# A change to a kernel

A Trainium2 kernel in Tile. Each change is traced through the code before it is run; then its result is given, and at the end why.

## The inputs

From the reference program:

~~~python
D_MODEL = 1024
BATCH = 1
SEQ = 512
DEPTH = 2
RW_HEADS = 8
RW_HEAD_DIM = 64
RW_WIDTH = RW_HEADS * RW_HEAD_DIM
RW_DECAY_RANK = 64
RW_ICLR_RANK = 64
RW_GATE_RANK = 128
RW_COLS = 3 * RW_WIDTH + RW_DECAY_RANK + RW_ICLR_RANK + RW_GATE_RANK
RW_GN_EPS = 64e-5
RET_HEADS = 4
RET_QK_DIM = 64
RET_V_DIM = 128
RET_QK_WIDTH = RET_HEADS * RET_QK_DIM
RET_V_WIDTH = RET_HEADS * RET_V_DIM
RET_COLS = 2 * RET_QK_WIDTH + 2 * RET_V_WIDTH
RET_CHUNK = 128
ROPE_BASE = 10000.0
SG_GROUPS = 4
SG_CHUNK = 128
SG_WIDTH = 512
SG_GROUP_DIM = SG_WIDTH // SG_GROUPS
SG_COLS = 2 * SG_WIDTH
N_BRANCH = 3
BRANCH_WIDTH = 512
GATE_COLS = N_BRANCH * D_MODEL
IN_COLS = RW_COLS + RET_COLS + SG_COLS + GATE_COLS
D_FF = 2816
CONV_WIDTH = 3
EPS = 1e-6
kernel_name = "hybrid_rwkv7_retention_sgu_gated_merge"
~~~

The reference program's inputs, by name, type and shape:

~~~text
x: float32 [1, 512, 1024]
norm1_g: float32 [2, 1024]
w_in: float32 [2, 1024, 7424]
rw_mu: float32 [2, 1792]
rw_w0: float32 [2, 512]
rw_w_up: float32 [2, 64, 512]
rw_a0: float32 [2, 512]
rw_a_up: float32 [2, 64, 512]
rw_g_up: float32 [2, 128, 512]
rw_k_k: float32 [2, 512]
rw_k_a: float32 [2, 512]
rw_r_k: float32 [2, 8, 64]
rw_lnx_g: float32 [2, 8, 64]
rw_lnx_b: float32 [2, 8, 64]
sg_ln_g: float32 [2, 512]
sg_ln_b: float32 [2, 512]
sg_w_s: float32 [2, 4, 128, 128]
sg_b: float32 [2, 4, 128]
w_branch: float32 [2, 3, 512, 1024]
w_out: float32 [2, 1024, 1024]
norm2_g: float32 [2, 1024]
ffn_w_up: float32 [2, 1024, 5632]
ffn_conv_w: float32 [2, 3, 5632]
ffn_conv_b: float32 [2, 5632]
ffn_w_down: float32 [2, 2816, 1024]
final_g: float32 [1024]
~~~

## The kernel

This version passes the check below. Parts that the changes do not touch are left out, as marked.

~~~python
import math
from contextlib import ExitStack, nullcontext, suppress
import numpy as np
import concourse.bass as bass
from concourse import mybir
F32 = mybir.dt.float32
F32R = mybir.dt.float32r
AF = mybir.ActivationFunctionType
ALU = mybir.AluOpType
AX = mybir.AxisListType
ADD, SUB, MUL, POW, MAX = ALU.add, ALU.subtract, ALU.mult, ALU.pow, ALU.max
L = 2
D = 1024
S = 512
NC = 4
NFF = 22
DFF = 2816
RWC, RETC, SGC = 1792, 1536, 1024
NU, NR, NFP = 31, 16, 39
FILL = (16, 2, 2)
NRAW = 3
AHEAD = {None: 2, "r": 3, "f": 3, "u": 5}
EXP_HALF = math.exp(-0.5)
PC = {}
_o = 0
for _n, _w in (("n1", 8), ("mu", 14), ("kk", 4), ("ka", 4), ("a0", 4), ("w0", 4), ("rk", 4), ("lg", 4), ("lb", 4),
               ("n2", 8), ("cw0", 44), ("cw1", 44), ("cw2", 44), ("cb", 44), ("fg", 8)):
    PC[_n] = _o
    _o += _w
NPC = _o
CC = {}
_o = 0
for _n, _w in (("ident", 128), ("le", 128), ("bones", 128), ("ones", 1), ("bones2", 2), ("rmask", 512), ("kdec", 4), ("rdec", 2), ("mhalf", 32)):
    CC[_n] = _o
    _o += _w
NCC = _o
class Emit:
    def __init__(self, ctx, tc, a, plan=None):
# ... lines 39 to 42 left out
        tp = lambda n, b, **k: ctx.enter_context(tc.tile_pool(name=n, bufs=b, **k))
        self.cp = tp("cp", 1)
        self.wp = tp("wp", 2)
        self.up = tp("up", NU)
        self.rg = tp("rg", NR)
        self.sp = tp("sp", 2)
        self.pa = tp("pa", 4, space=bass.MemoryType.PSUM)
        self.ps = tp("ps", 4, space=bass.MemoryType.PSUM)
        self.dp = tp("dp", 1, space=bass.MemoryType.DRAM)
        self.cnt = 0
    def nm(self, s):
        self.cnt += 1
        return f"{s}_{self.cnt}"
    def u(self, shape=(128, 512), dt=F32, n="u"):
        return self.up.tile(list(shape), dt, name=self.nm(n), tag="u")
    def acc(self, shape=(128, 512)):
        return self.pa.tile(list(shape), F32, name=self.nm("acc"), tag="acc")
    def sm(self, shape=(128, 512)):
        return self.ps.tile(list(shape), F32, name=self.nm("sm"), tag="sm")
    def small(self, shape, n="s", bufs=None):
        kw = {} if bufs is None else {"bufs": bufs}
        return self.sp.tile(list(shape), F32, name=self.nm(n), tag=n, **kw)
    def rw(self, shape, n, bufs):
        return self.rwp.tile(list(shape), F32, name=self.nm(n), tag=n, bufs=bufs)
    def r(self, shape=(128, 512), dt=F32, n="r"):
        return self.rg.tile(list(shape), dt, name=self.nm(n), tag="r")
    def unit(self, name, l, i, c0, n=512):
        at = len(self.used)
        self.used.append((name, l, i, c0, n, self.pool))
        if self.plan is None:
            self.load(self.used[at])
            self.part(self.used[at])
            return self.parts.pop()
        assert self.plan[at] == self.used[at]
        while self.npart < len(self.plan):
            u = self.plan[self.npart]
            if self.npart > at and (self.npart - at > AHEAD[u[5]] or u[5] == "f" and self.fp is None):
                break
            while self.nraw < min(self.npart + NRAW, len(self.plan)):
                self.load(self.plan[self.nraw])
            self.part(u)
        return self.parts.pop(0)
    def load(self, u):
        name, l, i, c0, n, _ = u
        raw = self.wp.tile([128, 512], F32, name=self.nm("wr"), tag="wr", bufs=NRAW)
        with self.tc.high_priority():
            self.nc.sync.dma_start(raw[:, :n], self.a[name][l, i][:, c0:c0 + n])
        self.raws.append(raw)
        self.nraw += 1
    def part(self, u):
        raw, n, pool = self.raws.pop(0), u[4], u[5]
        if pool is None:
            hi, lo = [self.wp.tile([128, 512], F32R, name=self.nm(t), tag=t, bufs=3) for t in ("wh", "wl")]
        else:
            hi, lo = [{"f": self.f, "r": self.r, "u": self.u}[pool](dt=F32R, n=t) for t in ("sh", "sl")]
        with self.tc.high_priority() if pool is None else nullcontext():
            self.nc.scalar.copy(hi[:, :n], raw[:, :n])
            self.nc.vector.tensor_tensor(lo[:, :n], raw[:, :n], hi[:, :n], op=SUB)
        self.parts.append((hi, lo))
        self.npart += 1
    def split(self, src, al=None):
        al = al or self.u
        hi, lo = al(dt=F32R, n="hi"), al(dt=F32R, n="lo")
        self.nc.scalar.copy(hi, src)
        self.nc.vector.tensor_tensor(lo, src, hi, op=SUB)
        return hi, lo
    def mm3(self, ps, w, x, start, stop):
        (wh, wl), (xh, xl) = w, x
        mm = self.nc.tensor.matmul
        mm(ps, wh, xl, start=start, stop=False)
        mm(ps, wh, xh, start=False, stop=False)
        mm(ps, wl, xh, start=False, stop=stop)
    def matF(self, ps, w, xs):
        for _ in self.matFg(ps, w, xs):
            pass
    def matFg(self, ps, w, xs):
        K = len(xs)
        for k0 in range(0, K, 4):
            nk = min(4, K - k0)
            hi, lo = self.unit(*w[:3], w[3] + k0 * 128, nk * 128)
            for j in range(nk):
                k = k0 + j
                sl = slice(j * 128, j * 128 + 128)
                self.mm3(ps, (hi[:, sl], lo[:, sl]), xs[k], k == 0, k == K - 1)
            yield
    def colF(self, l, idx):
        ps = self.acc()
        self.matF(ps, ("wall", l, idx, 0), self.h)
        return ps
    def supK(self, l, idx):
        pss = [self.acc() for _ in range(NC)]
        for k in range(8):
            w = self.unit("wall", l, idx + k // 2, k % 2 * 512)
            xh, xl = self.h[k]
            for c in range(NC):
                cs = slice(c * 128, c * 128 + 128)
                self.mm3(pss[c], (xh[:, cs], xl[:, cs]), w, k == 0, k == 7)
            yield
        return pss
    def supT(self, l, idx):
        w = [self.unit("wall", l, idx + k // 2, k % 2 * 512) for k in range(8)]
        for c in range(NC):
            ps = self.acc()
            for k in range(8):
                (wh, wl), (xh, xl) = w[k], self.h[k]
                xh, xl = xh[:, c * 128:c * 128 + 128], xl[:, c * 128:c * 128 + 128]
                self.mm3(ps, (xh, xl), (wh, wl), k == 0, k == 7)
            yield c, ps
    def norm_z(self, st, xj, gname):
        g = self.p(gname, len(st["z"]))
        hi, lo = self.u(dt=F32R, n="hi"), self.u(dt=F32R, n="lo")
        self.nc.scalar.activation(hi, xj, AF.Copy, scale=g)
        self.nc.vector.scalar_tensor_tensor(lo, xj, g, hi, op0=MUL, op1=SUB)
        st["z"].append((hi, lo))
    def norm_sq(self, st, xj):
        sq = self.u(n="sq")
        self.nc.scalar.activation(sq, xj, AF.Square)
        if st["acc"] is not None:
            self.nc.vector.tensor_tensor(sq, st["acc"], sq, op=ADD)
        st["acc"] = sq
    def norm_new(self):
        return {"z": [], "acc": None}
    def norm_stats(self, st):
        nc = self.nc
        pt = self.sm((128, 4))
        for c in range(NC):
            nc.tensor.matmul(pt[:, c:c + 1], st["acc"][:, c * 128:c * 128 + 128], self.c("ones")[:, 0:1], start=True, stop=True)
        ms = self.small((128, 4), "ms")
        nc.vector.tensor_scalar(ms, pt, 1.0 / D, 1e-6, op0=MUL, op1=ADD)
        self.rsT = self.small((128, 4), "rs")
        nc.gpsimd.tensor_tensor(self.rsT, ms, self.c("mhalf")[:, 0:4], op=POW)
    def norm_rows(self):
        pb = self.sm()
        for c in range(NC):
            self.nc.tensor.transpose(pb[:, c * 128:c * 128 + 128], self.rsT[:, c:c + 1].to_broadcast([128, 128]), self.c("ident"))
        self.rsF = self.small((128, 512), "rsF", bufs=1)
        self.nc.scalar.copy(self.rsF, pb)
    def firstF(self, l, ids, st):
        self.h = st["z"]
        pss = [self.acc() for _ in ids]
        gs = [self.matFg(ps, ("wall", l, i, 0), self.h) for ps, i in zip(pss, ids)]
        for n in range(2):
            for i, g in enumerate(gs):
                next(g)
                if n == 1 and i == 0:
                    self.norm_stats(st)
        self.norm_rows()
        return pss
    def c(self, n):
        i = list(CC).index(n)
        end = list(CC.values())[i + 1] if i + 1 < len(CC) else NCC
        return self.con[:, CC[n]:end]
    def p(self, n, j):
        return self.pc[:, PC[n] + j:PC[n] + j + 1]
    def run(self):
        nc, tc, a, V = self.nc, self.tc, self.a, self.nc.vector
        self.con = self.cp.tile([128, NCC], F32, name="con")
        self.rst = self.cp.tile([128, 512], F32, name="rst")
        self.bonesR = self.cp.tile([128, 128], F32R, name="bonesR")
        V.memset(self.rst, 1.0)
        wu = self.acc()
        for i in range(8):
            nc.tensor.matmul(wu[:, 0:256], self.rst[:, 0:128], self.rst[:, 256:512], start=True, stop=True)
        self.load_pc(0)
        st = self.norm_new()
        xs = [self.u(n="x") for _ in range(8)]
        with tc.high_priority():
            for j in range(8):
                (nc.sync if j == 0 else nc.gpsimd if j % 2 else nc.scalar).dma_start(xs[j], a["xT"][:, j, :])
        for j in range(8):
            self.norm_z(st, xs[j], "n1")
# ... lines 214 to 217 left out
        for l in range(L):
# ... lines 219 to 224 left out
            if l == L - 1:
                self.finish(l, act, x, st["acc"])
            self.rp.__exit__(None, None, None)
            self.fp = None
    def load_pc(self, l):
        self.pc = self.sp.tile([128, NPC], F32, name=self.nm("pc"), tag="pc")
        with self.tc.high_priority():
            self.nc.scalar.dma_start(self.pc, self.a["pcols"][l])
    def mixer(self, l, nst):
        self.pool = None
        with self.tc.tile_pool(name=f"rw{l}", bufs=1) as rp:
            self.rwp = rp
            self.filler = self.fillers(l)
            st = self.rwkv(l, nst)
        for _ in self.filler:
            pass
        self.rp = self.tc.tile_pool(name=f"ff{l}", bufs=NFP)
        self.fp = self.rp.__enter__()
        self.pool = "f"
        sg, out = self.sgu_v(l), self.rwkv_out(l, *st)
        for step in (sg, sg, out, sg, out, sg, out, out):
            next(step)
        yrw = self.yrw
        self.ret_heads()
        mg = []
        self.pool = "r"
        for c in range(NC):
            self.ret_chunk(c)
            self.merge(l, 0, yrw, mg, range(2 * c, 2 * c + 2))
        yret = self.ret_out()
        ysg = self.sgu_u(l)
        out = []
        for m in range(8):
            self.merge(l, 1, yret, mg, [m])
            out += self.merge(l, 2, ysg, mg, [m])
        return out
    def fillers(self, l):
        yield from self.gates(l)
        yield from self.ret_proj(l)
    def gates(self, l):
        self.gd = {}
        for br in range(3):
            for m in range(8):
                pg = self.acc()
                yield from self.matFg(pg, ("wall", l, 34 + br * 8 + m, 0), self.h)
                t = self.u(n="gth")
                self.nc.vector.tensor_tensor(t, pg, self.rsF, op=MUL)
                self.nc.scalar.activation(t, t, AF.Tanh, scale=0.5)
                d = self.dp.tile([128, 512], F32, name=self.nm("gd"))
                self.nc.scalar.dma_start(d, t)
                self.gd[br, m] = d
    def fill(self, n):
        for _ in range(n):
            next(self.filler, None)
    def f(self, shape=(128, 512), dt=F32, n="a"):
        return self.fp.tile(list(shape), dt, name=self.nm(n), tag="a")
    def rwkv(self, l, nst):
        nc, V, A, a = self.nc, self.nc.vector, self.nc.scalar, self.a
        T, P = nc.tensor, nc.gpsimd
        q8 = lambda t: t.rearrange("p (c t) -> p c t", t=64)
# ... lines 285 to 297 left out
        nc.scalar.dma_start(wua, a["wua"][l])
        Wh, Wl = self.split(wua)
        ready = dict(zip((12, 4, 0), self.firstF(l, (12, 4, 0), nst)))
        def col(m):
            ps = ready.pop(m) if m in ready else self.colF(l, m)
            p = self.r(n="rwp")
            V.tensor_tensor(p, ps, self.rsF, op=MUL)
            t = self.r(n="rwc")
            A.activation(t, p, AF.Identity, scale=omu[:, m:m + 1])
            V.scalar_tensor_tensor(t[:, 1:], p[:, :511], self.p("mu", m), t[:, 1:], op0=MUL, op1=ADD)
            return t
        wa = col(12)
        A.activation(wa[0:64, :], wa[0:64, :], AF.Tanh)
        Xh, Xl = self.split(wa)
        GB = self.rwp.tile([128, 32, 128], F32, name=self.nm("GB"))
        F = self.rwp.tile([128, 4, 8], F32, name=self.nm("F"))
        ub = self.rwp.tile([128, 4, 2, 64], F32, name=self.nm("UB"))
# ... lines 315 to 318 left out
        def cols3(m):
            kc.append(col(4 + m))
            rc.append(col(m))
            Vf.append(col(8 + m))
        def prep(m):
# ... lines 324 to 339 left out
            for i in range(4):
                T.matmul(pn[:, i, :], kkn[:, i * 128:i * 128 + 128], self.c("bones2"), start=True, stop=True)
            V.tensor_scalar(nw[:, m], pn, 1e-24, None, op0=MAX)
            A.activation(ld, pL, AF.Tanh, scale=0.5, bias=haw[:, 4 + m:5 + m])
            V.tensor_scalar(ld, ld, -0.5 * EXP_HALF, -0.5 * EXP_HALF, op0=MUL, op1=ADD)
            V.tensor_tensor_scan(ci, self.rst, ld, 0.0, op0=MUL, op1=ADD)
            V.tensor_tensor(cx[:, :, 1:65], q8(ci), q8(ci)[:, :, 31:32].to_broadcast([128, 8, 64]), op=SUB)
            V.tensor_scalar(cx[:, :, 0:1], q8(ci)[:, :, 31:32], -1.0, None, op0=MUL)
            Eout = ci
# ... lines 349 to 368 left out
            for g in range(2):
                pgs = [self.sm((128, 4, 128)) for _ in range(2)]
                for j in range(4):
                    c = 4 * g + j
                    for h in range(2):
                        T.matmul(pgs[h][:, j, :], bk[hv[h], c, :, :].rearrange("p a t -> p (a t)"), ag[hv[h], h, c, :], start=True, stop=True)
                for h in range(2):
                    o = 1 - h
# ... lines 377 to 381 left out
            d = bk[:, 0:7].rearrange("p c a t -> p c (a t)")
            P.tensor_tensor(d, d, f.unsqueeze(2).to_broadcast([128, 7, 128]), op=MUL)
            V.scalar_tensor_tensor(kp, r, self.p("rk", m), kp, op0=MUL, op1=MUL)
            kh, kl = self.split(kp, self.r)
            pbn = self.sm()
            T.matmul(pbn, self.bonesR, kl, start=True, stop=False)
            T.matmul(pbn, self.bonesR, kh, start=False, stop=True)
            V.tensor_tensor(kp, v, pbn, op=MUL)
            AG.append(ag); BK.append(bk); bv.append(kp)
# ... lines 391 to 403 left out
        V.tensor_scalar(gd, gd, 0.5, 0.5, op0=MUL, op1=ADD)
# ... lines 405 to 410 left out
        def vpair(c):
            pv = self.sm((128, 4, 128))
            for m in range(4):
                T.transpose(pv[:, m, :], Vf[m][:, c * 64:c * 64 + 128], self.c("ident"))
            wp = self.rw((128, 2, 4, 2, 64), "cs", 3)
            for i in range(2):
                W[c + i] = wp[:, i]
                for h in range(2):
                    A.copy(W[c + i][hv[1 - h], :, h, :], pv[hv[i], :, 64 * h:64 * h + 64])
# ... lines 420 to 422 left out
        for c in range(8):
# ... lines 424 to 438 left out
            for o, i in ((px, 0), (py, 64)):
                for m in range(4):
                    for h in range(2):
                        T.matmul(o[hv[h], m, :], AG[m][:, h, c, i:i + 64], w[:, m, h, :], start=m == 0, stop=i == 0, skip_group_check=True)
            A.copy(ub[hv[0], :, 0, :], px[hv[0]])
            V.tensor_copy(ub[hv[1], :, 1, :], px[hv[1]])
            self.fill(FILL[2])
            pu = self.sm((128, 2, 4, 64))
            for m in range(4):
                for h in range(2):
                    T.matmul(pu[hv[h], 0, m, :], GB[:, 8 * m + c, 0:64], ub[:, m, h, :], start=m == 0, stop=True, skip_group_check=True)
            A.copy(w[hv[0], :, 0, :], pu[hv[0], 0])
            V.tensor_copy(w[hv[1], :, 1, :], pu[hv[1], 0])
# ... lines 452 to 454 left out
            if c < 7:
                for m in range(4):
                    for h in range(2):
                        T.matmul(pu[hv[h], 1, m, :], bt[:, m, hv[h]], w[:, m, h, :], start=False, stop=True, skip_group_check=True)
                wn = W[c + 1]
                for h in range(2):
                    d = wn[hv[h], :, h, :]
                    if c == 0:
                        V.tensor_copy(d, pu[hv[h], 1])
                    else:
                        V.tensor_tensor(d, pu[hv[h], 1], fS[hv[h]], op=ADD)
                if c < 6:
                    fS = self.rw((128, 4, 64), "fS", 2)
                    for h in range(2):
                        P.tensor_tensor(fS[hv[h]], wn[hv[h], :, h, :], F[hv[h], :, c + 1:c + 2].to_broadcast([64, 4, 64]), op=MUL)
            for m in range(4):
                for h in range(2):
                    T.matmul(py[hv[h], m, :], GB[:, 8 * m + c, 64:128], ub[:, m, h, :], start=False, stop=True, skip_group_check=True)
            yr = hv[c % 2]
            for h in range(2):
# ... lines 475 to 479 left out
            V.tensor_reduce(s1, h8(y), axis=AX.X, op=ADD)
            V.tensor_scalar(s1, s1, 1.0 / 64, None, op0=MUL)
            V.tensor_tensor(h8(y), h8(y), s1.unsqueeze(2).to_broadcast([128, 8, 64]), op=SUB)
            sq = self.r(n="ysq")
            A.activation(sq, y, AF.Square)
            s2 = self.small((128, 8), "s2")
            V.tensor_reduce(s2, h8(sq), axis=AX.X, op=ADD)
            V.tensor_scalar(s2, s2, 1.0 / 64, 64e-5, op0=MUL, op1=ADD)
            rs = self.small((128, 8), "rs8")
            nc.gpsimd.tensor_tensor(rs, s2, self.c("mhalf")[:, 0:8], op=POW)
            V.tensor_tensor(h8(y), h8(y), rs.unsqueeze(2).to_broadcast([128, 8, 64]), op=MUL)
            yT.append(y)
        return yT, bv, gd
    def rwkv_out(self, l, yT, bv, gd):
        nc, V, A, T, a = self.nc, self.nc.vector, self.nc.scalar, self.nc.tensor, self.a
        gup = self.f()
        nc.scalar.dma_start(gup, a["gup"][l])
        gw, gx = self.split(gup, self.f), self.split(gd, self.f)
        self.yrw = []
        for m in range(4):
            ms = slice(m * 128, m * 128 + 128)
            pt = self.sm()
            for c in range(NC):
                T.transpose(pt[:, c * 128:c * 128 + 128], yT[c][:, ms], self.c("ident"))
            t = self.f(n="yF")
            A.activation(t, pt, AF.Identity, scale=self.p("lg", m), bias=self.p("lb", m))
            V.tensor_tensor(t, t, bv[m], op=ADD)
            pg = self.sm()
            self.mm3(pg, (gw[0][:, ms], gw[1][:, ms]), gx, True, True)
            V.tensor_tensor(t, t, pg, op=MUL)
            self.yrw.append(self.split(t, self.f))
            yield
    def solve(self, G, n2):
        V, A, T = self.nc.vector, self.nc.scalar, self.nc.tensor
        flat = lambda t: t.rearrange("p t s -> p (t s)")
        grp = [slice(32 * i, 32 * i + 32) for i in range(4)]
        def diag(d):
            for i, R in enumerate(grp):
                g = G[R, :, 32 * (i % 2):32 * (i % 2) + 32]
                o, s = (d[R], g) if d is GD else (g, d[R])
                if i < 2:
                    A.copy(o, s)
                else:
                    self.nc.gpsimd.tensor_copy(o, s)
        GD = self.rw((128, 32, 32), "cs", 3)
        diag(GD)
        NS = self.rw((128, 32, 32), "cs", 3)
        TS = self.rw((128, 32, 32), "cs", 3)
        TMP = self.rwp.tile([128, 288], F32, name=self.nm("TMP"))
        V.memset(TS, 0.0)
        V.memset(flat(TS)[:, 0:1024:33], 1.0)
        V.transpose(NS, GD.rearrange("p u t -> p t u"))
        nu = TMP[:, 256:288]
        V.transpose(nu, n2)
        V.tensor_tensor(NS, NS, nu.unsqueeze(1).to_broadcast([128, 32, 32]), op=MUL)
        for k in range(31):
            r, c = 31 - k, k + 1
            tmp = TMP[:, :r * c].rearrange("p (r c) -> p r c", c=c)
            V.tensor_tensor(tmp, NS[:, k + 1:, k:k + 1].to_broadcast([128, r, c]),
                            TS[:, k:k + 1, :c].to_broadcast([128, r, c]), op=MUL)
            V.tensor_tensor(TS[:, k + 1:, :c], TS[:, k + 1:, :c], tmp, op=ADD)
        V.tensor_tensor(TS, TS, nu.unsqueeze(2).to_broadcast([128, 32, 32]), op=MUL)
        TD = self.rw((128, 32, 32), "cs", 3)
        V.transpose(TD.rearrange("p u s -> p s u"), TS.rearrange("p t s -> p s t"))
        TT = self.rw((128, 32, 32), "cs", 3)
        V.transpose(TT.rearrange("p u t -> p t u"), TS)
        diag(TT)
        lo = [slice(64 * h, 64 * h + 32) for h in range(2)]
        hi = [slice(64 * h + 32, 64 * h + 64) for h in range(2)]
        self.fill(FILL[0])
        for g in range(2):
            self.fill(FILL[1])
            us = range(16 * g, 16 * g + 16)
            zs = self.r((128, 16, 32), n="zs")
            z = [self.sm((128, 16, 32)) for _ in range(2)]
            for i, u in enumerate(us):
                for h in range(2):
                    T.matmul(z[h][hi[h], i, :], G[lo[h], u, 32:64], TD[lo[h], u, :], start=True, stop=True)
            for h in range(2):
                A.copy(zs[hi[h]], z[h][hi[h]])
            pt = [self.sm((128, 16, 32)) for _ in range(2)]
            for i, u in enumerate(us):
                for h in range(2):
                    T.matmul(pt[h][lo[h], i, :], zs[hi[h], i, :], TT[hi[h], u, :], start=True, stop=True)
            for h in range(2):
                A.copy(G[lo[h], 16 * g:16 * g + 16, 32:64], pt[h][lo[h]])
    def ret_proj(self, l):
        nc, V, A, a = self.nc, self.nc.vector, self.nc.scalar, self.a
        pss = yield from self.supK(l, 14)
        self.ro, self.kd, self.vt, self.yg, self.R = [], [], [], [], None
        for c, ps in enumerate(pss):
            if c % 2 == 0:
                tab = [self.u((128, 2, 256), n="tab") for _ in range(2)]
                for i in range(2):
                    nc.scalar.dma_start(tab[i], a["rot"][:, i, c:c + 2, :])
                kd2 = self.u((128, 2, 256), n="kd")
            s = self.u(n="qs")
            A.activation(s, ps, AF.Identity, scale=self.rsT[:, c:c + 1])
            src = s.rearrange("p (h e d) -> p h e d", e=2, d=32)
            Cc, Ss = [t[:, c % 2, :].rearrange("p (h d) -> p h d", d=32) for t in tab]
            o = self.u(n="ro")
            ov = o.rearrange("p (h e d) -> p h e d", e=2, d=32)
            b = self.u((128, 8, 2, 32), n="rb_")
            V.tensor_tensor(ov, src, Cc.unsqueeze(2).to_broadcast([128, 8, 2, 32]), op=MUL)
            V.tensor_tensor(b[:, :, 0, :], src[:, :, 1, :], Ss, op=MUL)
            V.tensor_tensor(b[:, :, 1, :], src[:, :, 0, :], Ss, op=MUL)
            V.tensor_tensor(ov[:, :, 0, :], ov[:, :, 0, :], b[:, :, 0, :], op=SUB)
            V.tensor_tensor(ov[:, :, 1, :], ov[:, :, 1, :], b[:, :, 1, :], op=ADD)
            self.ro.append(o)
            V.tensor_tensor(kd2[:, c % 2, :].rearrange("p (h d) -> p h d", d=64), o[:, 256:512].rearrange("p (h d) -> p h d", d=64),
                            self.c("kdec").unsqueeze(2).to_broadcast([128, 4, 64]), op=MUL)
            self.kd.append(kd2[:, c % 2, :])
        pss = yield from self.supK(l, 18)
        for c, ps in enumerate(pss):
            t = self.u(n="vt")
            A.activation(t, ps, AF.Identity, scale=self.rsT[:, c:c + 1])
            self.vt.append(t)
        pss = yield from self.supK(l, 22)
        for c, ps in enumerate(pss):
            g, th = self.u(n="sgg"), self.u(n="sth")
            A.activation(g, ps, AF.Identity, scale=self.rsT[:, c:c + 1])
            A.activation(th, g, AF.Tanh, scale=0.5)
            V.scalar_tensor_tensor(g, th, 1.0, g, op0=ADD, op1=MUL)
            self.yg.append(g)
    def ret_heads(self):
        A, V, T = self.nc.scalar, self.nc.vector, self.nc.tensor
        self.qB, self.kF = [], []
        for j in range(2):
            row = [self.r((128, 2, 2, 128), n="qB") for _ in range(2)]
            for q in row:
                for h in range(2):
                    self.nc.gpsimd.memset(q[64 * h:64 * h + 64, :, 1 - h, :], 0.0)
            self.qB.append(row)
        for j in range(4):
            pt = self.sm((128, 4, 128))
            for c in range(NC):
                T.transpose(pt[:, c, :], self.ro[c][:, j * 128:j * 128 + 128], self.c("ident"))
            if j < 2:
                for i in range(2):
                    for h in range(2):
                        hs = slice(64 * h, 64 * h + 64)
                        (A.copy if h else V.tensor_copy)(self.qB[j][i][hs, :, h, :], pt[hs, 2 * i:2 * i + 2, :])
            else:
                t = self.r((128, 4, 128), n="kF")
                A.copy(t, pt)
                self.kF.append(t)
    def ret_chunk(self, c):
        nc, V, A, T = self.nc, self.nc.vector, self.nc.scalar, self.nc.tensor
        R, v, g = self.R, self.vt[c], self.yg[c]
        q = [self.qB[j][c // 2][:, c % 2] for j in range(2)]
        scs = []
        for j in range(2):
            pS = self.sm((128, 2, 128))
            T.matmul(pS, self.kF[j][:, c, :], q[j], start=True, stop=True)
            sc = self.u((128, 2, 128), n="sc")
            V.tensor_tensor(sc, pS, self.c("rmask")[:, 256 * j:256 * j + 256].rearrange("p (h i) -> p h i", i=128), op=MUL)
            scs.append(sc)
        for j in range(2):
            pO = self.sm((128, 2, 128))
            if c > 0:
                for h in range(2):
                    T.matmul(pO[:, h, :], q[j][:, h, :], R[:, j, :], start=h == 0, stop=False, skip_group_check=True)
            for h in range(2):
                hs = slice((2 * j + h) * 128, (2 * j + h) * 128 + 128)
                T.matmul(pO[:, h, :], scs[j][:, h, :], v[:, hs], start=c == h == 0, stop=True, skip_group_check=True)
            y = self.u((128, 2, 128), n="ry")
            A.copy(y, pO)
            sq = self.u((128, 2, 128), n="rsq")
            A.activation(sq, y, AF.Square)
            ss = self.small((128, 2), "rss")
            V.tensor_reduce(ss, sq, axis=AX.X, op=ADD)
            V.tensor_scalar(ss, ss, 4.0 / 128, 4e-6, op0=MUL, op1=ADD)
            rr = self.small((128, 2), "rrr")
            nc.gpsimd.tensor_tensor(rr, ss, self.c("mhalf")[:, 0:2], op=POW)
            for h in range(2):
                o = g[:, (2 * j + h) * 128:(2 * j + h) * 128 + 128]
                V.scalar_tensor_tensor(o, y[:, h, :], rr[:, h:h + 1], o, op0=MUL, op1=MUL)
        if c < NC - 1:
            pk = self.sm((128, 2, 128))
            for h in range(4):
                hs = slice(64 * (h % 2), 64 * (h % 2) + 64)
                T.matmul(pk[hs, h // 2, :], self.kd[c][:, h * 64:h * 64 + 64], v[:, h * 128:h * 128 + 128], start=True, stop=True)
            Rn = self.small((128, 2, 128), "R")
            if c == 0:
                V.tensor_copy(Rn, pk)
            else:
                for j in range(2):
                    V.scalar_tensor_tensor(Rn[:, j, :], R[:, j, :], self.c("rdec")[:, j:j + 1], pk[:, j, :], op0=MUL, op1=ADD)
            self.R = Rn
    def ret_out(self):
        out = []
        for h in range(4):
            pt = self.sm()
            for c in range(NC):
                self.nc.tensor.transpose(pt[:, c * 128:c * 128 + 128], self.yg[c][:, h * 128:h * 128 + 128], self.c("ident"))
            out.append(self.split(pt, self.f))
        return out
    def sgu_v(self, l):
        nc, V, A, a = self.nc, self.nc.vector, self.nc.scalar, self.a
        lg, lb = self.u(), self.u()
        nc.scalar.dma_start(lg, a["sglg"][l:l + 1, :].to_broadcast([128, 512]))
        nc.scalar.dma_start(lb, a["sglb"][l:l + 1, :].to_broadcast([128, 512]))
        self.vg = []
        for c, ps in self.supT(l, 30):
            v = self.r(n="sgv")
            A.activation(v, ps, AF.Gelu, scale=self.rsT[:, c:c + 1])
            st = self.small((128, 6), "bst")
            V.bn_stats(st, v)
            mv = self.small((128, 2), "bmv")
            V.bn_aggr(mv, st)
            ve = self.small((128, 1), "bve")
            V.tensor_scalar(ve, mv[:, 1:2], 1e-6, None, op0=ADD)
            rs = self.small((128, 1), "brs")
            nc.gpsimd.tensor_tensor(rs, ve, self.c("mhalf")[:, 0:1], op=POW)
            V.tensor_scalar(v, v, mv[:, 0:1], rs[:, 0:1], op0=SUB, op1=MUL)
            V.tensor_tensor(v, v, lg, op=MUL)
            V.tensor_tensor(v, v, lb, op=ADD)
            self.vg.append(v)
            yield
    def sgu_u(self, l):
        nc, V, A, T, a = self.nc, self.nc.vector, self.nc.scalar, self.nc.tensor, self.a
        bs = self.u((128, 4, 128))
        nc.scalar.dma_start(bs.rearrange("p g i -> p (g i)"), a["sgb"][l:l + 1, :].to_broadcast([128, 512]))
        ws = self.u((128, 4, 128))
        nc.scalar.dma_start(ws, a["sgw"][l])
        V.tensor_tensor(ws, ws, self.c("le").unsqueeze(1).to_broadcast([128, 4, 128]), op=MUL)
        out = []
        for g in range(4):
            pu = self.colF(l, 26 + g)
            ug = self.u(n="sgu")
            V.tensor_tensor(ug, pu, self.rsF, op=MUL)
            A.activation(ug, ug, AF.Gelu)
            pm = self.sm((128, 4, 128))
            for c in range(NC):
                T.matmul(pm[:, c, :], self.vg[c][:, g * 128:g * 128 + 128], ws[:, g, :], start=True, stop=True)
            t = self.u((128, 4, 128), n="sgm")
            V.tensor_tensor(t, pm, bs[:, g, :].unsqueeze(1).to_broadcast([128, 4, 128]), op=ADD)
            t2 = t.rearrange("p c i -> p (c i)")
            V.tensor_tensor(t2, t2, ug, op=MUL)
            out.append(self.split(t2, self.f))
        return out
    def merge(self, l, br, y, mg, ms):
        nc, V = self.nc, self.nc.vector
        out = []
        for m in ms:
            t = self.f(n="gth")
            nc.gpsimd.dma_start(t, self.gd[br, m])
            ps = self.acc()
            self.matF(ps, ("wall", l, 58 + br * 4 + m // 2, m % 2 * 512), y)
            V.scalar_tensor_tensor(t, t, 1.0, ps, op0=ADD, op1=MUL)
            if br == 0:
                mg.append(t)
                continue
            V.tensor_tensor(mg[m], mg[m], t, op=ADD)
            if br == 2:
                out.append(self.split(mg[m], self.f))
        return out
    def wout(self, l, mg, xd, st):
        nc, V = self.nc, self.nc.vector
        out = []
        for m in range(8):
            xi = self.u(n="xi")
            nc.sync.dma_start(xi, xd[m])
            ps = self.acc()
            self.matF(ps, ("wall", l, 70 + m, 0), mg)
            V.scalar_tensor_tensor(xi, ps, 0.5, xi, op0=MUL, op1=ADD)
            out.append(xi)
# ... lines 747 to 749 left out
    def ffn_up(self, l, st):
        nc, V, A = self.nc, self.nc.vector, self.nc.scalar
        nt = [0]
        def at():
            nt[0] += 1
            return (self.f if nt[0] <= NFP else self.r)(dt=F32R, n="ah")
        act = []
        first = self.firstF(l, (78, 79), st)
        for i in range(NFF):
            cs = []
            for j in (i, NFF + i):
                ps = first.pop(0) if first else self.colF(l, 78 + 2 * i + (j >= NFF))
                u = self.u(n="fu")
                V.tensor_tensor(u, ps, self.rsF, op=MUL)
# ... lines 764 to 778 left out
    def ffn_down(self, l, act, x, st):
        nc, V = self.nc, self.nc.vector
        if l < L - 1:
            self.load_pc(l + 1)
        xd = []
        for m in range(8):
            if l == L - 1 and m == 7:
                break
            ps = self.acc()
            self.matF(ps, ("wdn", l, m, 0), act)
            V.scalar_tensor_tensor(x[m], ps, 0.5, x[m], op0=MUL, op1=ADD)
# ... lines 790 to 792 left out
            if l < L - 1:
                d = self.dp.tile([128, 512], F32, name=self.nm("xd"))
                nc.gpsimd.dma_start(d, x[m])
                xd.append(d)
        return x, xd
    def finish(self, l, act, x, acc):
        nc, V, A, T = self.nc, self.nc.vector, self.nc.scalar, self.nc.tensor
        self.pool = "u"
        w = [self.unit("wdn", l, 7, k * 512, min(512, DFF - k * 512)) for k in range(6)]
        pt = self.sm((128, 4))
        for c in range(NC):
            T.matmul(pt[:, c:c + 1], acc[:, 128 * c:128 * c + 128], self.c("ones"), start=c == 0, stop=False, skip_group_check=True)
        hs = [slice(0, 256), slice(256, 512)]
        pss = [self.acc((128, 256)) for _ in range(2)]
        def prod(h, k0, k1):
            for k in range(k0, k1):
                ks = slice(k % 4 * 128, k % 4 * 128 + 128)
                (wh, wl), (xh, xl) = w[k // 4], act[k]
                self.mm3(pss[h], (wh[:, ks], wl[:, ks]), (xh[:, hs[h]], xl[:, hs[h]]), k == 0, k == NFF - 1)
        def stats(h):
            xi = x[7][:, hs[h]]
            V.scalar_tensor_tensor(xi, pss[h], 0.5, xi, op0=MUL, op1=ADD)
            sq = self.u((128, 256), n="sq")
            A.activation(sq, xi, AF.Square)
            for e in range(2):
                c = 2 * h + e
                T.matmul(pt[:, c:c + 1], sq[:, 128 * e:128 * e + 128], self.c("ones"), start=False, stop=True, skip_group_check=True)
            ms, rs = self.small((128, 2), "ms"), self.small((128, 2), "rs")
            V.tensor_scalar(ms, pt[:, 2 * h:2 * h + 2], 1.0 / D, 1e-6, op0=MUL, op1=ADD)
            nc.gpsimd.tensor_tensor(rs, ms, self.c("mhalf")[:, 0:2], op=POW)
            return rs
        def out(h, rs):
            pb = self.sm((128, 256))
            for e in range(2):
                T.transpose(pb[:, 128 * e:128 * e + 128], rs[:, e:e + 1].to_broadcast([128, 128]), self.c("ident"))
            for j in range(8):
                t = self.u((128, 256), n="o")
                V.scalar_tensor_tensor(t, x[j][:, hs[h]], self.p("fg", j), pb, op0=MUL, op1=MUL)
                (nc.sync if j % 2 else nc.scalar).dma_start(self.a["out"][:, j, hs[h]], t)
        prod(0, 0, NFF)
        prod(1, 0, 3)
# ... lines 834 to 840 left out
_INV_FREQ = [float.fromhex(s) for s in (
# ... lines 842 to 847 left out
    "0x1.a38fca0000000p-11 0x1.37b8240000000p-11 0x1.cf31380000000p-12 0x1.5822940000000p-12 "
    "0x1.ff5c2c0000000p-13 0x1.7bec160000000p-13 0x1.1a44b60000000p-13 0x1.a36e2e0000000p-14").split()]
def _constants():
    i = np.arange(128)
# ... lines 852 to 857 left out
    con["bones2"] = ((i[:, None] // 64) == np.arange(2)[None]).astype(np.float64)
    lg = np.log(1.0 - 2.0 ** (-5.0 - np.arange(4))).astype(np.float32).astype(np.float64)
    rm = le[:, None, :] * np.exp(-(i[:, None, None] + 1.0) * lg[None, :, None]) * 0.125
    con["rmask"] = rm.reshape(128, 512)
    con["kdec"] = np.exp((127.0 - i[:, None]) * lg[None]) * 0.125
    con["rdec"] = np.exp(128.0 * lg)[2 * np.arange(2)[None] + i[:, None] // 64]
    con["mhalf"] = np.full((128, 32), -0.5)
    c = np.concatenate([con[n] for n in CC], 1).astype(np.float32)
    ang = np.arange(S, dtype=np.float32)[:, None] * np.asarray(_INV_FREQ, np.float32)[None]
    cs = np.stack([np.cos(ang.astype(np.float64)), np.sin(ang.astype(np.float64))], 0)
    qd = np.exp((np.arange(S) % 128 + 1.0)[:, None] * lg[None])
    q = cs[:, :, None, :] * qd[None, :, :, None]
    k = np.repeat(cs[:, :, None, :], 4, 2)
    rot = np.stack([q, k], 2).reshape(2, 4, 128, 256).transpose(2, 0, 1, 3)
    return c, np.ascontiguousarray(rot).astype(np.float32)
def _chunks(w):
    K, N = w.shape
    return w.reshape(K // 128, 128, N // 128, 128).transpose(2, 1, 0, 3).reshape(N // 128, 128, K)
def _tblock(w):
    return w.reshape(4, 2, 128, 512).transpose(0, 2, 1, 3).reshape(4, 128, 1024)
def _cols(v):
    return v.reshape(-1, 128).T
def _layout(i):
    wall, wdn, pcols = [], [], []
    for l in range(L):
        w = i["w_in"][l]
# ... lines 884 to 894 left out
        parts.append(_chunks(i["ffn_w_up"][l]).reshape(2, NFF, 128, 1024).transpose(1, 0, 2, 3).reshape(2 * NFF, 128, 1024))
        wall.append(np.concatenate(parts, 0))
        wdn.append(_chunks(i["ffn_w_down"][l]))
        c = {"n1": i["norm1_g"][l], "mu": i["rw_mu"][l], "kk": i["rw_k_k"][l], "ka": i["rw_k_a"][l], "a0": i["rw_a0"][l], "w0": i["rw_w0"][l],
             "rk": i["rw_r_k"][l], "lg": i["rw_lnx_g"][l], "lb": i["rw_lnx_b"][l], "n2": i["norm2_g"][l],
             "cw0": i["ffn_conv_w"][l, 0], "cw1": i["ffn_conv_w"][l, 1], "cw2": i["ffn_conv_w"][l, 2],
             "cb": i["ffn_conv_b"][l], "fg": i["final_g"]}
        pcols.append(np.concatenate([_cols(c[n]) for n in PC], 1))
    con, rot = _constants()
    return {
        "xT": i["x"][0].T.reshape(8, 128, S).transpose(1, 0, 2),
        "con": con, "rot": rot,
        "wall": np.stack(wall), "wdn": np.stack(wdn), "pcols": np.stack(pcols),
        "wua": np.concatenate([i["rw_w_up"], i["rw_a_up"]], 1), "gup": i["rw_g_up"],
        "sglg": i["sg_ln_g"], "sglb": i["sg_ln_b"],
        "sgb": i["sg_b"].reshape(L, 512),
        "sgw": i["sg_w_s"].transpose(0, 3, 1, 2),
# ... lines 912 to 914 left out
def kernel(**inputs):
# ... lines 916 to 920 left out
    for last in (False, True):
        nc = _bacc.Bacc("TRN2", target_bir_lowering=False, num_devices=1)
        args = {n: nc.dram_tensor(n, v.shape, F32, kind="ExternalInput").ap() for n, v in arrays.items()}
        args["out"] = nc.dram_tensor("out", (128, 8, S), F32, kind="ExternalOutput").ap()
# ... lines 925 to 934 left out
~~~

## The check

Each version is built for the chip and then run in the instruction-level simulator with its race detector on. The run must end, and the outputs must be finite and agree with the reference within bounds. A version can fail by a data race, a semaphore race, a deadlock, NaN or inf, wrong values, a read of memory that it has not written, or a refusal by the build. The simulator fills memory that was never written with NaN and refuses most reads of bytes that still belong to an earlier tile. Tile gives a tile its slot at its first write; tiles of one tag take their slots in the order in which the code first writes them, while other ready work may be reordered; a deadlock over slots is found when the kernel is built. The race detector takes semaphore waits and drains, with what follows from them, as order. Queue order serves between TensorE's matmuls and transposes, except in the row-tile case below; on another engine it does not order a compute instruction's write after an earlier compute instruction's read, whatever the distance. It also counts as data races, when nothing orders them, two engines on one PSUM bank and 32-partition quadrant, reads included; two matmuls from different row tiles of one tiling mode into one bank and quadrant; and two Pool instructions in which different Q7 cores both read or both write the same 16 partitions, the cores being counted from each operand's start partition. A wait on an engine's compute instruction covers its earlier compute instructions. Most reads of SBUF or PSUM bytes last written under another tensor's name are refused, padding included.

## Change 1, to the kernel above

~~~diff
--- before.py
+++ after.py
@@ -139,15 +139,6 @@
                 self.mm3(pss[c], (xh[:, cs], xl[:, cs]), w, k == 0, k == 7)
             yield
         return pss
-    def supT(self, l, idx):
-        w = [self.unit("wall", l, idx + k // 2, k % 2 * 512) for k in range(8)]
-        for c in range(NC):
-            ps = self.acc()
-            for k in range(8):
-                (wh, wl), (xh, xl) = w[k], self.h[k]
-                xh, xl = xh[:, c * 128:c * 128 + 128], xl[:, c * 128:c * 128 + 128]
-                self.mm3(ps, (xh, xl), (wh, wl), k == 0, k == 7)
-            yield c, ps
     def norm_z(self, st, xj, gname):
         g = self.p(gname, len(st["z"]))
         hi, lo = self.u(dt=F32R, n="hi"), self.u(dt=F32R, n="lo")
@@ -241,17 +232,15 @@
         self.rp = self.tc.tile_pool(name=f"ff{l}", bufs=NFP)
         self.fp = self.rp.__enter__()
         self.pool = "f"
-        sg, out = self.sgu_v(l), self.rwkv_out(l, *st)
-        for step in (sg, sg, out, sg, out, sg, out, out):
-            next(step)
-        yrw = self.yrw
         self.ret_heads()
+        yrw = self.rwkv_out(l, *st)
         mg = []
         self.pool = "r"
         for c in range(NC):
             self.ret_chunk(c)
             self.merge(l, 0, yrw, mg, range(2 * c, 2 * c + 2))
         yret = self.ret_out()
+        self.sgu_affine(l)
         ysg = self.sgu_u(l)
         out = []
         for m in range(8):
@@ -261,6 +250,7 @@
     def fillers(self, l):
         yield from self.gates(l)
         yield from self.ret_proj(l)
+        yield from self.sgu_v(l)
     def gates(self, l):
         self.gd = {}
         for br in range(3):
@@ -495,7 +485,7 @@
         gup = self.f()
         nc.scalar.dma_start(gup, a["gup"][l])
         gw, gx = self.split(gup, self.f), self.split(gd, self.f)
-        self.yrw = []
+        out = []
         for m in range(4):
             ms = slice(m * 128, m * 128 + 128)
             pt = self.sm()
@@ -507,8 +497,8 @@
             pg = self.sm()
             self.mm3(pg, (gw[0][:, ms], gw[1][:, ms]), gx, True, True)
             V.tensor_tensor(t, t, pg, op=MUL)
-            self.yrw.append(self.split(t, self.f))
-            yield
+            out.append(self.split(t, self.f))
+        return out
     def solve(self, G, n2):
         V, A, T = self.nc.vector, self.nc.scalar, self.nc.tensor
         flat = lambda t: t.rearrange("p t s -> p (t s)")
@@ -566,13 +556,12 @@
     def ret_proj(self, l):
         nc, V, A, a = self.nc, self.nc.vector, self.nc.scalar, self.a
         pss = yield from self.supK(l, 14)
-        self.ro, self.kd, self.vt, self.yg, self.R = [], [], [], [], None
+        self.ro, self.vt, self.yg, self.R = [], [], [], None
         for c, ps in enumerate(pss):
             if c % 2 == 0:
                 tab = [self.u((128, 2, 256), n="tab") for _ in range(2)]
                 for i in range(2):
                     nc.scalar.dma_start(tab[i], a["rot"][:, i, c:c + 2, :])
-                kd2 = self.u((128, 2, 256), n="kd")
             s = self.u(n="qs")
             A.activation(s, ps, AF.Identity, scale=self.rsT[:, c:c + 1])
             src = s.rearrange("p (h e d) -> p h e d", e=2, d=32)
@@ -586,9 +575,6 @@
             V.tensor_tensor(ov[:, :, 0, :], ov[:, :, 0, :], b[:, :, 0, :], op=SUB)
             V.tensor_tensor(ov[:, :, 1, :], ov[:, :, 1, :], b[:, :, 1, :], op=ADD)
             self.ro.append(o)
-            V.tensor_tensor(kd2[:, c % 2, :].rearrange("p (h d) -> p h d", d=64), o[:, 256:512].rearrange("p (h d) -> p h d", d=64),
-                            self.c("kdec").unsqueeze(2).to_broadcast([128, 4, 64]), op=MUL)
-            self.kd.append(kd2[:, c % 2, :])
         pss = yield from self.supK(l, 18)
         for c, ps in enumerate(pss):
             t = self.u(n="vt")
@@ -605,7 +591,7 @@
         A, V, T = self.nc.scalar, self.nc.vector, self.nc.tensor
         self.qB, self.kF = [], []
         for j in range(2):
-            row = [self.r((128, 2, 2, 128), n="qB") for _ in range(2)]
+            row = [self.f((128, 2, 2, 128), n="qB") for _ in range(2)]
             for q in row:
                 for h in range(2):
                     self.nc.gpsimd.memset(q[64 * h:64 * h + 64, :, 1 - h, :], 0.0)
@@ -620,7 +606,7 @@
                         hs = slice(64 * h, 64 * h + 64)
                         (A.copy if h else V.tensor_copy)(self.qB[j][i][hs, :, h, :], pt[hs, 2 * i:2 * i + 2, :])
             else:
-                t = self.r((128, 4, 128), n="kF")
+                t = self.f((128, 4, 128), n="kF")
                 A.copy(t, pt)
                 self.kF.append(t)
     def ret_chunk(self, c):
@@ -655,10 +641,13 @@
                 o = g[:, (2 * j + h) * 128:(2 * j + h) * 128 + 128]
                 V.scalar_tensor_tensor(o, y[:, h, :], rr[:, h:h + 1], o, op0=MUL, op1=MUL)
         if c < NC - 1:
+            kd = self.r((128, 4, 64), n="kd")
+            V.tensor_tensor(kd, self.ro[c][:, 256:512].rearrange("p (h d) -> p h d", d=64),
+                            self.c("kdec").unsqueeze(2).to_broadcast([128, 4, 64]), op=MUL)
             pk = self.sm((128, 2, 128))
             for h in range(4):
                 hs = slice(64 * (h % 2), 64 * (h % 2) + 64)
-                T.matmul(pk[hs, h // 2, :], self.kd[c][:, h * 64:h * 64 + 64], v[:, h * 128:h * 128 + 128], start=True, stop=True)
+                T.matmul(pk[hs, h // 2, :], kd[:, h, :], v[:, h * 128:h * 128 + 128], start=True, stop=True)
             Rn = self.small((128, 2, 128), "R")
             if c == 0:
                 V.tensor_copy(Rn, pk)
@@ -676,12 +665,10 @@
         return out
     def sgu_v(self, l):
         nc, V, A, a = self.nc, self.nc.vector, self.nc.scalar, self.a
-        lg, lb = self.u(), self.u()
-        nc.scalar.dma_start(lg, a["sglg"][l:l + 1, :].to_broadcast([128, 512]))
-        nc.scalar.dma_start(lb, a["sglb"][l:l + 1, :].to_broadcast([128, 512]))
         self.vg = []
-        for c, ps in self.supT(l, 30):
-            v = self.r(n="sgv")
+        pss = yield from self.supK(l, 30)
+        for c, ps in enumerate(pss):
+            v = (self.r if c < 2 else self.u)(n="sgv")
             A.activation(v, ps, AF.Gelu, scale=self.rsT[:, c:c + 1])
             st = self.small((128, 6), "bst")
             V.bn_stats(st, v)
@@ -692,10 +679,15 @@
             rs = self.small((128, 1), "brs")
             nc.gpsimd.tensor_tensor(rs, ve, self.c("mhalf")[:, 0:1], op=POW)
             V.tensor_scalar(v, v, mv[:, 0:1], rs[:, 0:1], op0=SUB, op1=MUL)
+            self.vg.append(v)
+    def sgu_affine(self, l):
+        V, a = self.nc.vector, self.a
+        lg, lb = self.f(), self.f()
+        self.nc.scalar.dma_start(lg, a["sglg"][l:l + 1, :].to_broadcast([128, 512]))
+        self.nc.scalar.dma_start(lb, a["sglb"][l:l + 1, :].to_broadcast([128, 512]))
+        for v in self.vg:
             V.tensor_tensor(v, v, lg, op=MUL)
             V.tensor_tensor(v, v, lb, op=ADD)
-            self.vg.append(v)
-            yield
     def sgu_u(self, l):
         nc, V, A, T, a = self.nc, self.nc.vector, self.nc.scalar, self.nc.tensor, self.a
         bs = self.u((128, 4, 128))
~~~

### Trace

1. Hunks in order.
 - `supT` is deleted: it was the eight-units-at-once projection.
 - `mixer`: the step interleave goes. `ret_heads` now precedes a plain `rwkv_out`, and `sgu_affine` is called before `sgu_u`.
 - `fillers`: `sgu_v` becomes a third filler.
 - `rwkv_out`: from generator to function, `self.yrw` becomes a list `out`.
 - `ret_proj`: the `kd2` tiles (tag "u", two) and `self.kd` go.
 - `ret_heads`: qB (four) and kF (two) move from tag "r" to tag "a".
 - `ret_chunk`: a `kd` tile of tag "r" is made per chunk from `self.ro[c]`.
 - `sgu_v`: `supK(l, 30)`, tiles 0 and 1 in "r", 2 and 3 in "u". The lg/lb affine moves to `sgu_affine`, with lg and lb in tag "a".

2. Names. Printed uses of `self.kd`, `self.yrw` and `supT` all disappear with the diff. `yrw = self.rwkv_out(l, *st)` receives four (hi, lo) pairs, the form that `merge` hands to `matF`. Parts of `run`, `wout`, `ffn_up`, `finish` and `rwkv` are left out and are not guessed at.

3. Does the generator still fill `self.vg`? `supK` yields after each of its eight k and returns `pss`. `for _ in self.filler: pass` runs past the last yield, so the loop over four accumulators executes before `ret_heads`. `self.h` is still the norm1 list and `self.rsT` the norm1 statistics, since only `firstF` and `norm_stats` replace them. Closed by that drain loop.

4. Arithmetic. `supT` loaded `("wall", l, idx + k // 2, k % 2 * 512)` and multiplied h[k] columns of chunk c by it, with three matmuls per k, start at k = 0 and stop at k = 7. `supK` loads the same blocks and issues the same three per chunk, with k outside. Each chunk has its own accumulator bank, so the four open groups do not clear each other's written-bits; the Trainium skill's PSUM page confines a clear to one bank and its quadrants. For k = 0 each bank sees start, add, add; for k = 3 adds only; for k = 7 the last one stops. Values are unchanged.

5. Weight tiles. The old `supT` held eight units, in pool "f". Now `self.pool` is None during the drain, with wh/wl of three slots. `supK` holds one unit and `AHEAD[None]` is 2, so three pairs at most. The plan records `self.pool` at the call, and both traces meet the same value. Closed.

6. New boundary. After the None units, the plan goes straight to "r" units; formerly "f" units stood between, and were held back by `u[5] == "f" and self.fp is None`. At the last unit of `supK(l, 30)`, index n, `npart - at > 3` stops at n+4, so n+1 to n+3 have their parts created in "r": six tiles, before the sgv tiles. Does tag "r" (16) jam? The printed lines keep yT (four), bv (four) and gd if it is a `col` tile (one): 9. With 6 prefetched, 15; sgv0 makes 16; sgv1 has no slot yet.

7. Who frees a slot for sgv1? The readers of yT, bv and gd are in `rwkv_out`, later in the code. Its tiles are gup, gw, gx, yF and splits, all from `self.f`, with PSUM from `sm`; `self.mm3(pg, ...)` also writes an `sm` tile. None needs "r", an accumulator or sgv1. Before it, in tags "a" and "sm", stands `ret_heads`, which needs only `ro` and the identity. So `rwkv_out` proceeds while sgv1 waits, the first release (gd after its split) admits it, and sgv2 and sgv3 are in another tag. sgv1 holds only its accumulator meanwhile. The wait has no cycle.

8. Tag "r" afterwards. Writing order is sgv1, kd0, then the two tiles of unit n+4 at the first merge. Live: sgv 2, units at most 4 x 2 = 8, kd 1 or a few ahead; 16 suffice once the nine are gone. kd0 needs only ro[0] and the constant `kdec`; kd1 follows units whose slots are freed by merge matmuls on `yrw`, which exists. For c = 3 no kd is made.

9. Tag "u" (31). Held after the drain: h 16, ro 4, vt 4, yg 4, sgv 2 = 30. During `ret_proj` the peak is lower: 16 + 4 + 4 + 4 plus one `sth` is 29. In chunk 0, ro[3] is free after `ret_heads` because no kd reads it, so 29 are held. sc0 and sc1 make 31. The ry tile for j = 0 needs a slot: pO for j = 0 reads only scs[0] and v, then scs[0] is released and ry takes its slot. Then y and sq are freed by the reduce and the scaling of `o`. Chunk 1 holds at most 28 and is looser, and chunk 3 has also lost ro[1] and ro[2]. Closed by `kd` and the pO matmuls, which do not allocate in "u".

10. Tag "a" (39). qB 4, kF 2, gup 1, gw 2, gx 2, yF up to 4, yrw 8: at most 23. In branch 0: 6 + 8 + mg 8 + a few gth. Later mg 8, yret 8, lg and lb 2, ysg 8: 26 plus transients. In the final loop the output pairs replace mg: at m = 7 it is 16 + 1 + 8 + 8 + a transient. Fits, and all tiles are the same 2 KiB, so the pools do not grow.

11. qB contents. In its new slots, partitions 0-63 get a zero in `[:, 1, :]` and a copy in `[:, 0, :]`; partitions 64-127 the reverse. `pt[hs, 2 * i:2 * i + 2, :]` fills both chunks. `q[:, c % 2]` therefore reads only bytes written under qB. The memset is GpSimd on SBUF, which is legal; kF is written whole by `A.copy(t, pt)`.

12. kd. `V.tensor_tensor(kd, self.ro[c][:, 256:512]..., ...)` writes all 256 elements; `kd[:, h, :]` reads 64 of them. It carries the values of the deleted kd2, because nothing writes `ro` after `self.ro.append(o)`. The cross-engine order from VectorE to TensorE is a tracked dependency of one tile.

13. Affine. `sgu_v` appends v after `op0=SUB, op1=MUL`; `sgu_affine` then multiplies by lg and adds lb before `sgu_u` reads `self.vg`. Same formula, same rows, and lg and lb are filled whole by the broadcast DMAs. In code order, `sgu_u` reads a v only after all four are affine.

14. PSUM. Four accumulators of `supK` fill tag acc exactly. They wait for the previous projection's activations, which need only "u" tiles, and merge's accumulators follow the four Gelu reads; the Gelu of sgv1 is settled in step 7. `small` tags bst, bmv, bve and brs rotate two slots with immediate consumers.

15. Weighing. No wrong index, unwritten read or illegal operand appears. The riskiest point is sgv1 in a full tag "r", with the near-full tag "u" second; the first is closed by `gw, gx = self.split(gup, self.f), self.split(gd, self.f)`, which needs no "r" slot, the second by kd and pO. The remaining risk is in hidden long-lived tiles. The forecast is that the version passes.

Verdict before the run: it passes the check (chance of passing: 85 in 100).

### Result

The version passed the check.

## Why change 1 passed

A near version deadlocked:

~~~text
DeadlockException: Deadlock detected!
Tile wr_772_3875 (needed by I-3876, InstDMACopy from kernel.py::89) is waiting for a slot of tag 'wr' of pool 'wp' (bufs=3); all of that tag's slots are held by wr_687_3600, wr_690_3618, wr_767_3853.
Tile qB_713_3683 (needed by I-3685, InstMemset from kernel.py::597) is waiting for a slot of tag 'r' of pool 'rg' (bufs=16); all of that tag's slots are held by rwc_107_436, rwc_149_645, rwc_191_854, rwc_87_347, sgv_693_3636, sgv_698_3647, sh_685_3584, sh_688_3602, sh_691_3620, sl_686_3585, sl_689_3603, sl_692_3621, y_355_1812, y_427_2212, y_499_2612, y_565_2997.
[cut]
~~~

From that version to this one:

~~~diff
--- before.py
+++ after.py
@@ -592,5 +592,5 @@
         self.qB, self.kF = [], []
         for j in range(2):
-            row = [self.r((128, 2, 2, 128), n="qB") for _ in range(2)]
+            row = [self.f((128, 2, 2, 128), n="qB") for _ in range(2)]
             for q in row:
                 for h in range(2):
@@ -607,5 +607,5 @@
                         (A.copy if h else V.tensor_copy)(self.qB[j][i][hs, :, h, :], pt[hs, 2 * i:2 * i + 2, :])
             else:
-                t = self.r((128, 4, 128), n="kF")
+                t = self.f((128, 4, 128), n="kF")
                 A.copy(t, pt)
                 self.kF.append(t)
~~~

`ret_heads` is now written before `rwkv_out`, while tag "r" is full. The near version's message shows it: four `rwc`, four `y`, two `sgv` and three `sh`/`sl` pairs, 4 + 4 + 2 + 6 = 16. There, `self.r((128, 2, 2, 128), n="qB")` asked for a seventeenth, and its memset `I-3685` waited.

The `y` tiles are freed only by the transposes in `rwkv_out`, each into `pt = self.sm()`. The `rwc` tiles match `bv`, added there too, and the weight pairs are read in `merge`, which needs `yrw`. Tag "sm" has four slots, and `ret_heads` writes four `pt` earlier in the code. Without qB and kF their copies cannot run, so they likely keep all four and the transposes of `rwkv_out` never start. The message is cut and prints no "sm" line, so that link is inferred from the code. The printed `wr` wait concerns weights loaded ahead, which free none of these slots.

With `self.f((128, 2, 2, 128), n="qB")` and `self.f((128, 4, 128), n="kF")`, `ret_heads` needs nothing from "r". It drains its `pt` tiles, `rwkv_out` follows, and "r" empties. The deciding rule is slot order within a tag, from the check's description and the code.

On a chip. No chip run of this version is shown, and a pass in the simulator leaves that open.

The trace in hindsight. The forecast was right. Step 7 decided it: `ret_heads` and `rwkv_out` draw only on "a" and "sm", so full "r" cannot stop them. It did not say that four `pt` tiles would fill "sm" if qB stayed in "r". The message does not refute step 6's "sgv1 has no slot yet": it lists the holders at the deadlock, 8 + 6 + 2 = 16, when the split of gd, which needs only "a" slots, can already have run and admitted sgv1, as step 7 says. Whether gd was ever in "r" stays open, since step 6 rested on an "if" about left-out lines. Step 15 ranks the sgv1 wait as riskiest, while the wait that the near version's message shows in "r" is that of qB. The pass settles the doubt about hidden long-lived tiles in "r" and "u".

To carry over. When a change writes one stage ahead of the stage that empties a full tag, check that the earlier stage needs no slot of that tag while its tiles can fill another tag, here four PSUM slots, that the emptying stage needs.
